# A change to a kernel

A Trainium2 kernel in Tile. Each change is traced through the code before it is run; then its result is given, and at the end why.

## The inputs

From the reference program:

~~~python
D_MODEL = 1024
BATCH = 1
SEQ = 256
DEPTH = 2
PLE_DIM = 256
HEAD_DIM = 64
DIFF_HEADS = 4
DSA_HEADS = 8
IDX_HEADS = 8
IDX_DIM = 64
TOPK_MAX = 256
N_GROUPS = 4
EXPERTS_PER_GROUP = 8
TOP_K_IN_GROUP = 2
D_EXPERT = 256
ROPE_THETA = 500000.0
ROT_DIM = HEAD_DIM // 4
Q_BLOCK = 128
LN_EPS = 1e-5
NEG_INF = -1e30
ALPHA = (2 * DEPTH) ** 0.25
BETA = (8 * DEPTH) ** -0.25
DIFF_WIDTH = DIFF_HEADS * 2 * HEAD_DIM
DSA_WIDTH = DSA_HEADS * HEAD_DIM
SPLIT_SIZES = (DIFF_WIDTH, DIFF_WIDTH, DIFF_WIDTH, DSA_WIDTH, DSA_WIDTH, DSA_WIDTH,
               IDX_HEADS * IDX_DIM, IDX_DIM, IDX_HEADS, D_MODEL, D_MODEL)
W_IN_COLS = sum(SPLIT_SIZES)
MLA_HEADS = 8
MLA_Q_RANK = 256
MLA_KV_RANK = 128
MLA_NOPE = 64
MLA_ROPE = 32
MLA_V = 64
MOBA_HEADS = 8
MOBA_HEAD_DIM = 64
MOBA_BLOCK = 256
MOBA_TOPK = 3
MOBA_Q_CHUNK = 32
RET_HEADS = 4
RET_QK_DIM = 64
RET_V_DIM = 128
RET_CHUNK = 128
RET_THETA = 10000.0
PARTIAL_ROPE_DIV = 4
ATTN_Q_BLOCK = 128
D_FF = 4 * D_MODEL
NORM_EPS = 1e-6
def setup_inputs(seed=0):
    out = dict(first_inputs(seed))
    for name, value in second_inputs(seed + 1).items():
        if name != "x":
            out[name + "_2"] = value
    return out
def setup_inputs(seed=0):
    import zlib
    import numpy as np
    out = dict(_drawn_inputs(seed))
    spreads = {}
    factors = {'diff_subln_g': 6.784,
     'b_route_group': 3.896,
     'b_route_expert': 4.376,
     'attn_norm_2': 2.962,
     'mla_q_norm_2': 8.0,
     'mla_kv_norm_2': 8.0,
     'ret_gn_w_2': 6.491,
     'ret_gn_b_2': 6.42,
     'final_norm_2': 7.451,
     'mlp_norm_2': 5.239}
    for name, (base, spread) in spreads.items():
        noise = np.random.default_rng([zlib.crc32(name.encode()), seed]).standard_normal(out[name].shape)
        drawn = base * np.exp(spread * noise) if base else spread * noise
        out[name] = __import__('jax').numpy.asarray(drawn.astype(out[name].dtype))
    for name, factor in factors.items():
        out[name] = (out[name] * factor).astype(out[name].dtype)
    return out
~~~

## The kernel

This version passes the check below. Parts that the changes do not touch are left out, as marked.

~~~python
import math
from collections import deque
from contextlib import ExitStack
import numpy as np
import concourse.bass as bass
import concourse.tile as tile
from concourse import mybir
from concourse._compat import with_exitstack
import concourse._compat as _compat
def _warn_once_fixed(msg, *args, **kwargs):
    kwargs.pop("level", None)
    pass
_compat.warn_once_per_call_stack = _warn_once_fixed
_compat.log.warn_once_per_call_stack = _warn_once_fixed
try:
    import concourse.bass as _b
    _b.log.warn_once_per_call_stack = _warn_once_fixed
except Exception:
    pass
FT = mybir.dt.float32
FR = mybir.dt.float32r
BF = mybir.dt.bfloat16
I32 = mybir.dt.int32
U32 = mybir.dt.uint32
AF = mybir.ActivationFunctionType
OP = mybir.AluOpType
AX = mybir.AxisListType
PSUM = bass.MemoryType.PSUM
D = 1024
S = 256
L1 = 2
L2 = 2
ALPHA = (2 * L1) ** 0.25
NEG = -1e30
SLOTS = 64
NE = 32
NSLOT = 37
W_SPLIT = {"dq": 0, "dk": 512, "dv": 1024, "sq": 1536, "sk": 2048, "sv": 2560,
           "iq": 3072, "ga": 3656, "gb": 4680}
C_ID, C_CM, C_I64, C_I8, C_SLOT, C_LT, C_INV, C_RT = 0, 128, 512, 576, 584, 585, 713, 721
RT_W = {"mla": 32, "moba": 16, "ret": 64}
C_DEC = C_RT + 4 * (32 + 16 + 64)
C_W = C_DEC + 1024
def rope_cols(name):
    o = C_RT
    for k, w in RT_W.items():
        if k == name:
            return o, w
        o += 4 * w
# ... lines 50 to 78 left out
GAINS = [("ln1_g", 8), ("ln1_b", 8), ("ln2_g", 8), ("ln2_b", 8), ("attn_norm_2", 8),
         ("mlp_norm_2", 8), ("mla_q_norm_2", 2), ("mla_kv_norm_2", 1)]
def gain_col(name, l):
    o = 0
    for n, w in GAINS:
        if n == name:
            return o + l * w
        o += 2 * w
N_GAIN = sum(2 * w for _, w in GAINS)
class Unit:
    def __init__(self, src, width, jobs):
        self.src, self.width, self.jobs = src, width, jobs
        self.raw = self.hi = self.lo = None
class Load:
    def __init__(self, key, parts):
        self.key, self.parts = key, parts
        self.raw = None
class Chunk:
    def __init__(self, name, xs, units, ns, on_done=None):
        self.name, self.xs, self.units, self.ns, self.on_done = name, xs, units, ns, on_done
        self.acc = None
        self.misc = False
        self.total = {}
        for u in units:
            for (kb, n, c0, w) in u.jobs:
                self.total[n] = self.total.get(n, 0) + 1
        self.seen = {}
def col_chunk(w, c0, width, nkb):
    units = []
    for k in range(0, nkb, 2):
        nk = min(2, nkb - k)
        src = w[k * 128:(k + nk) * 128, c0:c0 + width].rearrange("(i p) c -> p i c", p=128)
        units.append(Unit(src, nk * width, [(k + i, 0, i * width, width) for i in range(nk)]))
    return units
def row_units(w, nkb, width=1024):
    units = []
    for k in range(nkb):
        src = w[k * 128:(k + 1) * 128, :width]
        units.append(Unit(src, width, [(k, 0, 0, 512), (k, 1, 512, 512)]))
    return units
class Kern:
    def __init__(self, ctx, tc, a, out, dbg):
        self.ctx, self.tc, self.nc, self.a, self.out, self.dbg = ctx, tc, tc.nc, a, out, dbg
        self.live = 0
# ... lines 123 to 133 left out
        P = lambda n, b, **k: ctx.enter_context(tc.tile_pool(name=n, bufs=b, **k))
        self.pc = P("consts", 1)
        self.pa = P("arena", NSLOT)
        self.ps = P("small", 2)
        self.pacc = P("acc", 4, space=PSUM)
        self.pm = P("misc", 4, space=PSUM)
    def nm(self, s):
        self.uid += 1
        return f"{s}_{self.uid}"
    def alloc(self, name, shape=(128, 1024), dt=FT):
        self.live += 1
        self.peak = max(self.peak, self.live)
        if name != "w":
            self.pk[self.rawmax] = max(self.pk.get(self.rawmax, 0), self.live - self.nraw)
        assert self.live <= NSLOT, (name, self.live)
        return self.pa.tile(list(shape), dt, name=self.nm(name), tag="A")
    def free(self, n=1):
        self.live -= n
        assert self.live >= 0
    CLS = {"c15": ("ix_rl", "sm_p", "pT", "ix_sc", "ix_wk", "ix_M"),
           "c2": ("D", "re_sg", "ml_r"),
           "c1": ("m_DT", "m_sg", "m_t1", "m_h", "m_hT", "la_j", "da_j", "ikT", "lgS", "xt_t", "su_jk", "rt_posT")}
    CLS = {t: c for c, ts in CLS.items() for t in ts}
    NCLS = {"c15": 10, "c2": 4, "c1": 12}
    def sm(self, shape, dt=FT, tag=None, bufs=2):
        cls = "c2" if tag.startswith("rp") else self.CLS.get(tag)
        if cls:
            return self.ps.tile(list(shape), dt, name=self.nm(tag), tag=cls, bufs=self.NCLS[cls])
        return self.ps.tile(list(shape), dt, name=self.nm(tag), tag=tag, bufs=bufs)
    def psum(self, shape=(128, 512), name="m"):
        return self.pm.tile([128, 512], FT, name=self.nm(name), tag="m", bufs=4)
    def accum(self):
        return self.pacc.tile([128, 512], FT, name=self.nm("acc"), tag="acc", bufs=4)
    def pump(self):
        while self.load_pos < len(self.plan) and self.nraw < self.rawmax and self.live < NSLOT - 1:
            e = self.plan[self.load_pos]
            self.load_pos += 1
            self.nraw += 1
            e.raw = self.alloc("w")
            if isinstance(e, Unit):
                dst = e.raw[:, :e.width]
                if len(e.src.shape) == 3:
                    dst = dst.rearrange("p (i c) -> p i c", i=e.src.shape[1])
                self.nc.sync.dma_start(dst, e.src)
            else:
                for sl, src in e.parts:
                    self.nc.sync.dma_start(sl(e.raw), src)
    def take(self, key):
        e = self.plan[self.use_pos]
        assert isinstance(e, Load) and e.key == key, (key, e.key if isinstance(e, Load) else e.jobs)
        self.pump()
        assert e.raw is not None
        self.use_pos += 1
        self.split_pos = max(self.split_pos, self.use_pos)
        self.nraw -= 1
        return e.raw
    def split(self, e):
        e.hi = self.alloc("wh", dt=FR)
        e.lo = self.alloc("wl", dt=FR)
        w = e.width
        self.nc.scalar.activation(e.hi[:, :w], e.raw[:, :w], AF.Copy)
        self.nc.vector.tensor_tensor(e.lo[:, :w], e.raw[:, :w], e.hi[:, :w], op=OP.subtract)
        self.nraw -= 1
        self.free()
# ... lines 198 to 219 left out
        mm = self.nc.tensor.matmul
# ... lines 221 to 237 left out
    def queue(self, ch):
        for i, u in enumerate(ch.units):
            self.fq.append((ch, u, i == len(ch.units) - 1))
    def fill(self, n=1):
        for _ in range(n):
            if not self.fq:
                return
            ch, u, last = self.fq.popleft()
            while ch is None:
                u[0][u[1][0]] = self.take(u[1])
                ch, u, last = self.fq.popleft()
            self.emit_unit(ch, u)
            if last:
                self.done.add(ch.name)
                if ch.on_done:
                    ch.on_done(ch)
    def need(self, name):
        while name not in self.done:
            assert self.fq, name
            self.fill(1)
    def drain(self):
        while self.fq:
            self.fill(1)
    def rsqrt(self, out, v, w):
        nc = self.nc
        sh = self.sm([128, w], I32, "rs_i")
        t = self.sm([128, w], FT, "rs_t")
        q = self.sm([128, w], FT, "rs_q")
        nc.vector.tensor_scalar(sh, v.bitcast(I32), 1, None, op0=OP.logical_shift_right)
        nc.vector.tensor_scalar(out.bitcast(I32), sh, -1.0, float(0x5F3759DF), op0=OP.mult, op1=OP.add)
        for _ in range(3):
            nc.vector.tensor_tensor(t, out, out, op=OP.mult)
            nc.vector.tensor_tensor(q, t, v, op=OP.mult)
            nc.vector.tensor_scalar(q, q, -0.5, 1.5, op0=OP.mult, op1=OP.add)
            nc.vector.tensor_tensor(out, out, q, op=OP.mult)
    def split_evac(self, hi, lo, src):
        self.nc.scalar.activation(hi, src, AF.Copy)
        self.nc.vector.tensor_tensor(lo, src, hi, op=OP.subtract)
    def xT_from(self, tiles, cols=1024, g=None, b=None, fill=0):
# ... lines 277 to 329 left out
    def rope(self, v, nh, half, cc, ss):
        g = self.nc.gpsimd
        w = 2 * half
        t1 = self.sm([128, nh, w], FT, f"rp1_{nh}_{w}")
        t2 = self.sm([128, nh, w], FT, f"rp2_{nh}_{w}")
        g.tensor_tensor(t1, v[:, :, 0:w], cc[:, None, :].to_broadcast([128, nh, w]), op=OP.mult)
        g.tensor_tensor(t2[:, :, 0:half], v[:, :, half:w], ss[:, None, 0:half].to_broadcast([128, nh, half]), op=OP.mult)
        g.tensor_tensor(t2[:, :, half:w], v[:, :, 0:half], ss[:, None, half:w].to_broadcast([128, nh, half]), op=OP.mult)
        g.tensor_tensor(v[:, :, 0:w], t1, t2, op=OP.add)
    def softmax(self, ps, mask, tag, bufs=4):
        nc = self.nc
# ... lines 341 to 344 left out
        R = ((0, 128), (128, 384))
        for t, (a, b) in enumerate(R):
            nc.vector.tensor_tensor_reduce(out=p[:, a:b], in0=ps[:, a:b], in1=mask[:, a:b], scale=1.0,
                                           scalar=-3e38, op0=OP.add, op1=OP.max, accum_out=mx[:, t:t + 1])
        nc.vector.tensor_scalar(mx, mx, -1.0, None, op0=OP.mult)
        for t, (a, b) in enumerate(R):
            nc.scalar.activation(p[:, a:b], p[:, a:b], AF.Exp, bias=mx[:, t:t + 1], accum_out=su[:, t:t + 1])
        nc.vector.reciprocal(r, su)
        return p, r
    def scores(self, ps, qT, kT, rows):
        mm = self.nc.tensor.matmul
        mm(ps[:, 0:128], qT[rows, 0:128], kT[rows, 0:128], start=True, stop=True)
        mm(ps[:, 128:384], qT[rows, 128:256], kT[rows, 0:256], start=True, stop=True)
    def pT(self, p, eng):
        ps = self.psum()
        for i in range(3):
            self.nc.tensor.transpose(ps[:, i * 128:(i + 1) * 128], p[:, i * 128:(i + 1) * 128], self.ident)
        o = self.sm([128, 384], FT, "pT", 3)
        if eng == "act":
            self.nc.scalar.activation(o, ps[:, :384], AF.Copy)
        else:
            self.nc.vector.tensor_copy(o, ps[:, :384])
        return o
    def softmax_heads(self, nh, qk, v_of, mask, dstT, fills=(1, 1)):
        nc, mm = self.nc, self.nc.tensor.matmul
        st = {}
        def s0(h):
            ps = self.psum()
            qT, kT, rows = qk(h)
            self.scores(ps, qT, kT, rows)
            p, r = self.softmax(ps, mask, "sm_p")
            nc.vector.tensor_scalar(p[:, 0:128], p[:, 0:128], r[:, 0:1], None, op0=OP.mult)
            nc.vector.tensor_scalar(p[:, 128:384], p[:, 128:384], r[:, 1:2], None, op0=OP.mult)
            st[h] = p
        def s1(h):
            st[h] = self.pT(st[h], "act" if h % 2 else "dve")
        def s2(h):
            if h % 2 == 0:
                st["o"] = self.psum()
            o = st["o"]
            a = 64 * (h % 2)
            mm(o[a:a + 64, 0:256], v_of(h, 0), st[h][:, 0:256], start=True, stop=False)
            mm(o[a:a + 64, 128:256], v_of(h, 1), st[h][:, 256:384], start=False, stop=True)
            if h % 2 == 1:
                hi, lo = dstT(h // 2)
                self.split_evac(hi, lo, o[:, 0:256])
# ... lines 391 to 399 left out
    def layer_norm(self, r, eps):
        nc = self.nc
        out = []
        mv = self.sm([128, 2, 2], FT, "ln_mv")
        for t in range(2):
            st = self.sm([128, 2, 6], FT, "ln_st")
            for i in range(2):
                nc.vector.bn_stats(st[:, i, :], r[t][:, i * 512:(i + 1) * 512])
            nc.vector.bn_aggr(mv[:, t, :], st)
        ve = self.sm([128, 2], FT, "ln_ve")
        nc.vector.tensor_scalar(ve, mv[:, :, 1], eps, None, op0=OP.add)
        rs = self.sm([128, 2], FT, "ln_rs")
        self.rsqrt(rs, ve, 2)
        for t in range(2):
            nc.vector.tensor_scalar(r[t], r[t], mv[:, t, 0:1], rs[:, t:t + 1], op0=OP.subtract, op1=OP.mult)
        return r
    def affine(self, xh, key, tag):
        g = self.nc.gpsimd
        gb, bb = self.take(("vec", key + "_g")), self.take(("vec", key + "_b"))
        out = [self.alloc(tag) for _ in range(2)]
        for t in range(2):
            g.tensor_tensor(out[t], xh[t], gb, op=OP.mult)
            g.tensor_tensor(out[t], out[t], bb, op=OP.add)
        self.free(2)
        return out
    def rms_stats(self, x, width, eps):
        nc = self.nc
        ss = self.sm([128, 2], FT, "rm_ss")
        for t in range(2):
            junk = self.alloc("junk")
            nc.scalar.activation(junk[:, :width], x[t][:, :width], AF.Square, accum_out=ss[:, t:t + 1])
            self.free()
        ve = self.sm([128, 2], FT, "rm_ve")
        nc.vector.tensor_scalar(ve, ss, 1.0 / width, eps, op0=OP.mult, op1=OP.add)
        rs = self.sm([128, 2], FT, "rm_rs", 4)
        self.rsqrt(rs, ve, 2)
        return rs
    def tap(self, name, ap):
        if name in self.dbg:
            self.nc.gpsimd.dma_start(self.dbg[name], ap)
    def setup(self):
        nc, a = self.nc, self.a
        c = self.pc.tile([128, C_DEC], FT, name="cst")
        nc.scalar.dma_start(c[:, :512], a["consts"][:, :512])
        self.x = [self.alloc("x") for _ in range(2)]
        for t in range(2):
            nc.scalar.dma_start(self.x[t], a["x"][0, t * 128:(t + 1) * 128, :])
        nc.scalar.dma_start(c[:, 512:], a["consts"][:, 512:C_DEC])
        pos = self.pc.tile([128, 2], I32, name="pos")
        nc.scalar.dma_start(pos, a["positions"].rearrange("b (t p) -> p (b t)", p=128))
        self.gain = self.pc.tile([128, N_GAIN], FT, name="gain")
        nc.scalar.dma_start(self.gain, a["gains"])
        bc = lambda src, n: bass.AP(tensor=src.tensor, offset=src.offset, ap=[[0, 128], [1, n]])
        lp = self.alloc("lp", (128, 2, 4, 64))
        nc.scalar.dma_start(lp.rearrange("p l r c -> p (l r c)"), bc(a["diff_lambda"], 512))
        self.subg = self.pc.tile([128, 2, 128], FT, name="subg")
        nc.scalar.dma_start(self.subg.rearrange("p l c -> p (l c)"), bc(a["diff_subln_g"], 256))
        self.br = self.pc.tile([128, 2, 36], FT, name="br")
        nc.scalar.dma_start(self.br.rearrange("p l c -> p (l c)"), bc(a["b_route"], 72))
        wr = self.alloc("wr", (128, 576))
        nc.scalar.dma_start(wr, a["w_route"])
        self.wrh = self.pc.tile([128, 2, 8, 36], FR, name="wrh")
        self.wrl = self.pc.tile([128, 2, 8, 36], FR, name="wrl")
        wv = wr.rearrange("p (l k c) -> p l k c", l=2, k=8)
        self.ident = c[:, C_ID:C_ID + 128]
        self.cmask = c[:, C_CM:C_CM + 384]
        self.i64 = c[:, C_I64:C_I64 + 64]
        self.i8 = c[:, C_I8:C_I8 + 8]
        self.slotc = c[:, C_SLOT:C_SLOT + 1]
        self.cst = c
        self.pump()
        ang = self.sm([128, 2, 8], FT, "su_ang", 1)
        posf = self.sm([128, 2], FT, "su_pos", 1)
        nc.vector.tensor_copy(posf, pos)
        inv = c[:, C_INV:C_INV + 8]
        for t in range(2):
            nc.vector.tensor_scalar(ang[:, t, :], inv, posf[:, t:t + 1], None, op0=OP.mult)
        self.sincos(ang.rearrange("p t c -> p (t c)"))
        nc.vector.tensor_scalar(self.subg[:, 0], self.subg[:, 0], 1.0 - self.lam_init(0), None, op0=OP.mult)
        nc.vector.tensor_scalar(self.subg[:, 1], self.subg[:, 1], 1.0 - self.lam_init(1), None, op0=OP.mult)
        ll = self.sm([128, 2, 2], FT, "su_ll", 1)
        for l in range(2):
            for j in range(2):
                jk = self.sm([128, 64], FT, "su_jk", 2)
                nc.vector.scalar_tensor_tensor(jk, lp[:, l, 2 * j], 1.0, lp[:, l, 2 * j + 1], op0=OP.mult,
                                               op1=OP.mult, accum_out=ll[:, l, j:j + 1])
        le = self.sm([128, 2, 2], FT, "su_le", 1)
        nc.scalar.activation(le.rearrange("p a b -> p (a b)"), ll.rearrange("p a b -> p (a b)"), AF.Exp)
        self.nlam = self.pc.tile([128, 2], FT, name="nlam")
        nc.vector.tensor_tensor(self.nlam, le[:, :, 1], le[:, :, 0], op=OP.subtract)
        for l in range(2):
            nc.vector.tensor_scalar(self.nlam[:, l:l + 1], self.nlam[:, l:l + 1], self.lam_init(l), None,
                                    op0=OP.subtract)
        nc.scalar.activation(self.wrh, wv, AF.Copy)
        nc.vector.tensor_tensor(self.wrl, wv, self.wrh, op=OP.subtract)
        self.free(2)
        self.ltri = self.pc.tile([128, 128], BF, name="ltri")
        nc.vector.tensor_copy(self.ltri, c[:, C_LT:C_LT + 128])
        self.ones = self.pc.tile([128, 128], BF, name="ones")
        nc.vector.memset(self.ones, 1.0)
        self.esel = self.pc.tile([NE, NE, SLOTS], BF, name="esel")
        with_i = self.alloc("esel_i", (128, 1024))
        for i in range(2):
            nc.gpsimd.iota(with_i[:NE].rearrange("p (e s) -> p e s", e=16), pattern=[[1, 16], [0, 64]],
                           base=16 * i, channel_multiplier=-1, allow_small_or_imprecise_dtypes=True)
            nc.vector.tensor_scalar(self.esel[:, 16 * i:16 * i + 16, :],
                                    with_i[:NE].rearrange("p (e s) -> p e s", e=16), 0.0, None, op0=OP.is_equal)
        self.free()
    @staticmethod
    def lam_init(i):
        return 0.8 - 0.6 * math.exp(-0.3 * i)
    def sincos(self, ang):
        nc = self.nc
        n = 16
        T = lambda s: self.sm([128, n], FT, "sc_" + s, 1)
        ts, tt = nc.vector.tensor_scalar, nc.vector.tensor_tensor
        MAGIC = 12582912.0
        half_pi = math.pi / 2
        def parts(x):
            o, rest = [], x
            for bits in (10, 10, 11):
                e = math.floor(math.log2(rest)) if rest > 0 else 0
                q = 2.0 ** (e - bits + 1)
                v = math.floor(rest / q) * q
                o.append(v)
                rest -= v
            o.append(float(np.float32(rest)))
            return o
        r = T("r")
# ... lines 529 to 558 left out
        m1, m2, m3 = T("m1"), T("m2"), T("m3")
        ts(m1, q, 1.0, None, op0=OP.is_equal)
        ts(m2, q, 2.0, None, op0=OP.is_equal)
        ts(m3, q, 3.0, None, op0=OP.is_equal)
        tt(odd, m1, m3, op=OP.add)
        tt(sgs, m2, m3, op=OP.add)
# ... lines 565 to 579 left out
        self.cc1 = self.pc.tile([128, 2, 16], FT, name="cc1")
        self.ss1 = self.pc.tile([128, 2, 16], FT, name="ss1")
# ... lines 582 to 586 left out
    def vec(self, key, ap):
        src = bass.AP(tensor=ap.tensor, offset=ap.offset, ap=[[0, 128], [1, 1024]])
        return Load(("vec", key), [(lambda r: r, src)])
    def make_plan(self):
        a = self.a
# ... lines 592 to 659 left out
    def chunk(self, b, l, name, xs, ns=(0,), on_done=None):
        return Chunk(name, xs, self.ch[b, l, name], ns, on_done)
    def block1(self, l, g2=None, b2=None):
        nc, mm = self.nc, self.nc.tensor.matmul
# ... lines 664 to 674 left out
        def tok(names, width=1024):
            return [self.alloc(names) for _ in range(2)]
        def evac(dst, ch, w, eng, scale=1.0):
            for t in range(2):
                if eng[t] == "a":
                    nc.scalar.activation(dst[t], ch.acc[0, t][:, :w], AF.Copy, scale=scale)
                else:
                    nc.vector.tensor_copy(dst[t], ch.acc[0, t][:, :w])
        def d_iqa(ch):
            st["I"] = tok("iq")
            evac([st["I"][t][:, 0:292] for t in range(2)], ch, 292, "aa")
        def d_iqb(ch):
            I = st["I"]
            for t in range(2):
                nc.scalar.activation(I[t][:, 292:576], ch.acc[0, t][:, 0:284], AF.Copy)
                nc.vector.tensor_scalar(I[t][:, 640:648], ch.acc[0, t][:, 284:292], 8 ** -0.5, None, op0=OP.mult)
                self.rope(I[t][:, 0:576].rearrange("p (h d) -> p h d", d=64), 9, 8, self.cc1[:, t], self.ss1[:, t])
                nc.gpsimd.tensor_copy(I[t][:, 576:640], I[t][:, 512:576])
        def d_qk(name):
            def f(ch):
                tl = self.alloc(name, (128, 2, 512))
                evac([tl[:, t] for t in range(2)], ch, 512, "aa")
                for t in range(2):
                    self.rope(tl[:, t].rearrange("p (h d) -> p h d", d=64), 8, 8, self.cc1[:, t], self.ss1[:, t])
                st[name] = tl
            return f
        def d_v(name):
            def f(ch):
                tl = self.alloc(name, (128, 2, 512))
                evac([tl[:, t] for t in range(2)], ch, 512, "aa")
                st[name] = tl
            return f
        def d_g(name, n):
            def f(ch):
                if n == 0:
                    st[name] = tok(name)
                evac([st[name][t][:, 512 * n:512 * n + 512] for t in range(2)], ch, 512, "aa")
            return f
        C = lambda n, f: self.queue(self.chunk(1, l, n, xs, on_done=f))
# ... lines 714 to 726 left out
        I = st["I"]
        iqT = self.heads_T(I, 0, 4)
        ikT = self.sm([128, 1, 256], FT, "ikT", 1)
        self.heads_T(I, 512, 1, dst=ikT)
        sc = self.sm([128, 384], FT, "ix_sc", 1)
        wk = self.sm([128, 384], FT, "ix_wk", 1)
        RR = ((0, 128), (128, 384))
        pend = []
        def idx_fin(h, ps):
            rl = self.sm([128, 384], FT, "ix_rl", 2)
            nc.scalar.activation(rl, ps[:, :384], AF.Relu, scale=0.125)
            for t, (a, b) in enumerate(RR):
                w = I[t][:, 640 + h:641 + h]
                if h == 0:
                    nc.vector.tensor_scalar(sc[:, a:b], rl[:, a:b], w, None, op0=OP.mult)
                else:
                    nc.vector.scalar_tensor_tensor(sc[:, a:b], rl[:, a:b], w, sc[:, a:b], op0=OP.mult, op1=OP.add)
# ... lines 744 to 750 left out
        M = self.sm([128, 384], FT, "ix_M", 1)
# ... lines 752 to 768 left out
        H = {}
# ... lines 770 to 783 left out
        def a1(h):
            H[h] = self.pT(H[h], "act" if h % 2 else "dve")
        def a2(h):
            o = self.psum()
            aT = H[h]
            mm(o[:, 0:128], aT[:, 0:128], dv[:, 0, h * 128:(h + 1) * 128], start=True, stop=True)
            mm(o[:, 128:256], aT[:, 128:256], dv[:, 0, h * 128:(h + 1) * 128], start=True, stop=False)
            mm(o[:, 128:256], aT[:, 256:384], dv[:, 1, h * 128:(h + 1) * 128], start=False, stop=True)
            ov = o[:, :256].rearrange("p (t c) -> p t c", t=2)
            nc.vector.tensor_copy(o_sb[:, :, h * 128:(h + 1) * 128], ov)
            for t in range(2):
                jk = self.sm([128, 128], FT, "da_j", 2)
                nc.scalar.activation(jk, o[:, t * 128:(t + 1) * 128], AF.Square, accum_out=ss[:, t, h:h + 1])
# ... lines 797 to 836 left out
        def d_bd(n):
            def f(ch):
                for t in range(2):
                    ap = ga[t][:, 512 * n:512 * n + 512]
                    nc.vector.tensor_tensor(ap, ch.acc[0, t], ap, op=OP.mult)
            return f
        def d_bs(n):
            def f(ch):
                for t in range(2):
                    ap, bp = ga[t][:, 512 * n:512 * n + 512], gb[t][:, 512 * n:512 * n + 512]
                    nc.vector.tensor_tensor(bp, ch.acc[0, t], bp, op=OP.mult)
                    nc.vector.tensor_tensor(ap, ap, bp, op=OP.add)
            return f
# ... lines 850 to 862 left out
        def d_wo(n):
            def f(ch):
                for t in range(2):
                    sl = slice(512 * n, 512 * n + 512)
                    nc.vector.scalar_tensor_tensor(r[t][:, sl], x[t][:, sl], ALPHA, ch.acc[0, t], op0=OP.mult, op1=OP.add)
            return f
# ... lines 869 to 875 left out
        x1 = self.affine(xh, "ln1", "x1")
# ... lines 877 to 879 left out
    def moe(self, l, x1, x1s):
        nc, mm = self.nc, self.nc.tensor.matmul
        ts, tt = nc.vector.tensor_scalar, nc.vector.tensor_tensor
        self.rawmax = 17
        lgT = self.psum()
        jobs = []
        for kb in range(8):
            for w, xx in ((self.wrh, x1s[0]), (self.wrl, x1s[0]), (self.wrh, x1s[1])):
                jobs.append((w[:, l, kb, :], xx[kb]))
        for i, (w, xx) in enumerate(jobs):
            mm(lgT[:36, :256], w, xx, start=i == 0, stop=i == len(jobs) - 1)
        pr = self.take(("p",)) if False else None
        lgS = self.sm([36, 256], FT, "lgS", 1)
        nc.vector.tensor_copy(lgS, lgT[:36, :256])
        gt = [self.alloc("pg") for _ in range(2)]
        ptile = self.take(("p",))
        pv = ptile[:, :512].rearrange("p (t c) -> p t c", t=2)
        pT = self.psum()
        pTv = pT.rearrange("p (k t c) -> p k t c", k=2, t=2)
        ph = self.alloc("ph", (128, 2, 256), FR)
        pl = self.alloc("pl", (128, 2, 256), FR)
        for k in range(2):
            for t in range(2):
                nc.tensor.transpose(pTv[:, k, t, :], pv[:, t, k * 128:(k + 1) * 128], self.ident)
        self.split_evac(ph, pl, pT.rearrange("p (k c) -> p k c", k=2))
        self.free(1)
        lp = self.psum()
        for t in range(2):
            nc.tensor.transpose(lp[:, t * 36:(t + 1) * 36], lgS[:, t * 128:(t + 1) * 128], self.ident[:36, :36])
        def d_pg(n):
            def f(ch):
                for t in range(2):
                    nc.scalar.activation(gt[t][:, 512 * n:512 * n + 512], ch.acc[0, t], AF.Sigmoid)
            return f
        def d_pp(n):
            def f(ch):
                for t in range(2):
                    ap = gt[t][:, 512 * n:512 * n + 512]
                    tt(ap, ch.acc[0, t], ap, op=OP.mult)
            return f
# ... lines 920 to 922 left out
        for n in range(2):
            self.queue(self.chunk(1, l, f"pp{n}", pxs, on_done=d_pp(n)))
        sm = lambda shape, tag, dt=FT, bufs=1: self.sm(shape, dt, "rt_" + tag, bufs)
        lg = sm([128, 2, 36], "lg")
        tt(lg, lp[:, :72].rearrange("p (t c) -> p t c", t=2),
           self.br[:, None, l, :].to_broadcast([128, 2, 36]), op=OP.add)
        def smax(v, out):
            m = sm([128, 2], "m", bufs=2)
            nc.vector.tensor_reduce(m, v, axis=AX.X, op=OP.max)
            tt(out, v, m[:, :, None].to_broadcast([128, 2, 8]), op=OP.subtract)
            nc.scalar.activation(out.rearrange("p t c -> p (t c)"), out.rearrange("p t c -> p (t c)"), AF.Exp)
            nc.vector.tensor_reduce(m, out, axis=AX.X, op=OP.add)
            r = sm([128, 2], "rr", bufs=2)
            nc.vector.reciprocal(r, m)
            tt(out, out, r[:, :, None].to_broadcast([128, 2, 8]), op=OP.mult)
# ... lines 938 to 941 left out
        smax(gp, gpr)
        m8 = sm([128, 2, 8], "m8")
        mi = sm([128, 2, 8], "mi", U32)
        mf = sm([128, 2, 8], "mf")
        for t in range(2):
            nc.vector.max(m8[:, t, :], gpr[:, t, :])
            nc.vector.max_index(mi[:, t, :], m8[:, t, :], gpr[:, t, :])
        nc.vector.tensor_copy(mf, mi)
        ohg = sm([128, 2, 4], "ohg")
        tt(ohg, self.i8[:, None, 0:4].to_broadcast([128, 2, 4]), mf[:, :, 0:1].to_broadcast([128, 2, 4]), op=OP.is_equal)
        tmp = sm([128, 2, 4, 8], "tmp")
        for t in range(2):
            tt(tmp[:, t], lg[:, t, 4:36].rearrange("p (g e) -> p g e", g=4),
               ohg[:, t, :, None].to_broadcast([128, 4, 8]), op=OP.mult)
        el = sm([128, 2, 8], "el")
        nc.vector.tensor_reduce(el, tmp.rearrange("p t g e -> p t e g"), axis=AX.X, op=OP.add)
        epr = sm([128, 2, 8], "epr")
        smax(el, epr)
# ... lines 960 to 962 left out
        for t in range(2):
            nc.vector.max(e8[:, t, :], epr[:, t, :])
            nc.vector.max_index(ei[:, t, :], e8[:, t, :], epr[:, t, :])
        nc.vector.tensor_copy(ef, ei)
        sv = sm([128, 2], "sv")
        tt(sv, e8[:, :, 0], e8[:, :, 1], op=OP.add)
        nc.vector.reciprocal(sv, sv)
        tt(sv, sv, m8[:, :, 0], op=OP.mult)
        wv = sm([128, 2, 2], "wv")
        tt(wv, e8[:, :, 0:2], sv[:, :, None].to_broadcast([128, 2, 2]), op=OP.mult)
        oh = [sm([128, 2, 8], f"oh{i}") for i in range(2)]
        within = sm([128, 2, 8], "within")
        for i in range(2):
            tt(oh[i], self.i8[:, None, :].to_broadcast([128, 2, 8]), ef[:, :, i:i + 1].to_broadcast([128, 2, 8]), op=OP.is_equal)
        sel8 = sm([128, 2, 8], "sel8")
        tt(sel8, oh[0], oh[1], op=OP.add)
        tt(oh[0], oh[0], wv[:, :, 0:1].to_broadcast([128, 2, 8]), op=OP.mult)
        tt(oh[1], oh[1], wv[:, :, 1:2].to_broadcast([128, 2, 8]), op=OP.mult)
        tt(within, oh[0], oh[1], op=OP.add)
        comb = sm([128, 2, 4, 8], "comb")
        sel = sm([128, 2, 4, 8], "sel")
        for t in range(2):
            og = ohg[:, t, :, None].to_broadcast([128, 4, 8])
            tt(comb[:, t], within[:, t, None, :].to_broadcast([128, 4, 8]), og, op=OP.mult)
            tt(sel[:, t], sel8[:, t, None, :].to_broadcast([128, 4, 8]), og, op=OP.mult)
        combf = comb.rearrange("p t g e -> p t (g e)")
        self.comb = combf
        ch_ = sm([128, 2, 32], "combh", FR)
        cl_ = sm([128, 2, 32], "combl", FR)
        self.split_evac(ch_, cl_, combf)
        selb = sm([128, 2, 32], "selb", BF)
        self.tap(f"comb{l}", combf)
        nc.vector.tensor_copy(selb, sel.rearrange("p t g e -> p t (g e)"))
        self.fill(8)
        pp = self.psum()
        mm(pp[:, 0:32], self.ltri, selb[:, 0, :], start=True, stop=True)
        mm(pp[:, 32:64], self.ones, selb[:, 0, :], start=True, stop=False)
        mm(pp[:, 32:64], self.ltri, selb[:, 1, :], start=False, stop=True)
        mm(pp[:, 64:96], self.ones, selb[:, 0, :], start=True, stop=False)
        mm(pp[:, 64:96], self.ones, selb[:, 1, :], start=False, stop=True)
        posm = sm([128, 2, 32], "posm")
        nc.vector.scalar_tensor_tensor(posm, pp[:, 0:64].rearrange("p (t e) -> p t e", t=2), 1.0,
                                       sel.rearrange("p t g e -> p t (g e)"), op0=OP.add, op1=OP.mult)
        nc.vector.tensor_scalar(posm, posm, -1.0, None, op0=OP.add)
        self.posm = posm
        self.cnt = sm([128, 32], "cnt")
        nc.vector.tensor_copy(self.cnt, pp[:, 64:96])
        self.fill(2)
        pt_ = self.psum()
        for t in range(2):
            nc.tensor.transpose(pt_[:32, t * 128:(t + 1) * 128], posm[:, t, :], self.ident)
        posT = sm([32, 256], "posT", BF)
        nc.scalar.activation(posT, pt_[:32, :256], AF.Copy)
        xh = [self.alloc("x1h", (128, 8, 128), FR) for _ in range(2)]
        xl = [self.alloc("x1l", (128, 8, 128), FR) for _ in range(2)]
        for t in range(2):
            v = x1[t].rearrange("q (p j) -> q j p", j=8)
            nc.scalar.activation(xh[t], v, AF.Copy)
            nc.vector.tensor_tensor(xl[t], v, xh[t], op=OP.subtract)
        self.drain()
        self.free(2)
        self.free(4)
        for t in range(2):
            nc.vector.scalar_tensor_tensor(gt[t], x1[t], ALPHA, gt[t], op0=OP.mult, op1=OP.add)
        y = {(n, t): self.accum() for n in range(2) for t in range(2)}
        blk = {}
        def gather(b):
            Dm = self.sm([128, 2, 4, SLOTS], FR, "D", 2)
            tt(Dm, posm[:, :, 4 * b:4 * b + 4, None].to_broadcast([128, 2, 4, SLOTS]),
               self.i64[:, None, None, :].to_broadcast([128, 2, 4, SLOTS]), op=OP.is_equal)
            xg = [self.alloc("xg", (128, 4, 256)) for _ in range(2)]
            for f2 in range(4):
                ps = self.psum()
                for f in range(2):
                    fb = 2 * f2 + f
                    i = 0
                    for t in range(2):
                        dr = Dm[:, t].rearrange("p e s -> p (e s)")
# ... lines 1041 to 1047 left out
                else:
                    nc.scalar.activation(dst, src, AF.Copy)
            ps = self.psum()
            for pr_ in range(2):
                i = 0
# ... lines 1053 to 1062 left out
        P = {}
        def s_gu(i):
# ... lines 1065 to 1067 left out
            W = {(n, e, q): self.take(("exp", n, e, q)) for e in (e0, e0 + 1) for n in ("g", "u") for q in range(2)}
            self.pump()
            G = self.psum()
            for fb in range(8):
                q, j = divmod(fb, 4)
                for k, n in enumerate(("g", "u")):
                    for ee in range(2):
                        mm(G[64 * ee:64 * ee + 64, 256 * k:256 * k + 256],
# ... lines 1076 to 1084 left out
        def s_act(i):
            G, cs, W2 = P[i]
            sg = self.sm([128, 256], FT, "m_sg", 2)
            nc.scalar.activation(sg, G[:, :256], AF.Sigmoid)
            t1 = self.sm([128, 256], FT, "m_t1", 2)
            nc.vector.scalar_tensor_tensor(t1, G[:, :256], cs, sg, op0=OP.mult, op1=OP.mult)
            h = self.sm([128, 256], FT, "m_h", 2)
            tt(h, G[:, 256:512], t1, op=OP.mult)
            dps = self.psum()
            mm(dps[:, :256], self.esel[:, 2 * i:2 * i + 2, :].rearrange("p e s -> p (e s)"), posT, start=True, stop=True)
            DT = self.sm([128, 256], FR, "m_DT", 3)
            ts(DT, dps[:, :256], self.slotc, None, op0=OP.is_equal)
            P[i] = (h, W2, DT)
        def s_tr(i):
            h, W2, DT = P[i]
            ps = self.psum()
            for j in range(2):
                nc.tensor.transpose(ps[:, j * 128:(j + 1) * 128], h[:, j * 128:(j + 1) * 128], self.ident)
            hT = self.sm([128, 2, 128], FT, "m_hT", 2)
            nc.scalar.activation(hT, ps[:, :256].rearrange("p (j s) -> p j s", j=2), AF.Copy)
            P[i] = (hT, W2, DT)
        def s_down(i):
            hT, W2, DT = P[i]
            oh_ = self.alloc("oh", dt=FR)
            ol_ = self.alloc("ol", dt=FR)
            for n in range(2):
                ps = self.psum()
                for j in range(2):
                    for ee in range(2):
                        mm(ps[64 * ee:64 * ee + 64, :], hT[:, j, 64 * ee:64 * ee + 64],
                           W2[2 * i + ee, j][:, 512 * n:512 * n + 512], start=j == 0, stop=j == 1,
                           skip_group_check=True)
                sl = slice(512 * n, 512 * n + 512)
                self.split_evac(oh_[:, sl], ol_[:, sl], ps)
            self.free(4)
            P[i] = (oh_, ol_, DT)
        def s_scat(i):
            oh_, ol_, DT = P.pop(i)
            for n in range(2):
                sl = slice(512 * n, 512 * n + 512)
                for t in range(2):
                    mm(y[n, t], DT[:, t * 128:(t + 1) * 128], oh_[:, sl], start=i == 0, stop=False)
                    mm(y[n, t], DT[:, t * 128:(t + 1) * 128], ol_[:, sl], start=False, stop=i == 15)
            self.free(2)
        gather(0)
        for i in range(18):
            if i < 16:
                s_gu(i)
                s_act(i)
            if 0 <= i - 1 < 16:
                s_down(i - 1)
            if i < 16:
                s_tr(i)
            if i % 2 == 0 and i // 2 + 1 < 8:
                gather(i // 2 + 1)
            if 0 <= i - 1 < 16:
                s_scat(i - 1)
        self.free(4)
        for n in range(2):
            for t in range(2):
                sl = slice(512 * n, 512 * n + 512)
                tt(gt[t][:, sl], y[n, t], gt[t][:, sl], op=OP.add)
        self.free(2)
        self.tap(f"r{l}", gt[0])
        self.xhat = self.layer_norm(gt, 1e-5)
    def block2(self, l):
        nc, mm = self.nc, self.nc.tensor.matmul
        ts, tt = nc.vector.tensor_scalar, nc.vector.tensor_tensor
        self.done = set()
        st = {}
        self.rawmax = 5
        ga_ = self.gain[:, gain_col("attn_norm_2", l):gain_col("attn_norm_2", l) + 8]
        if l == 0:
            g2 = self.gain[:, gain_col("ln2_g", 1):gain_col("ln2_g", 1) + 8]
            b2 = self.gain[:, gain_col("ln2_b", 1):gain_col("ln2_b", 1) + 8]
            gg = self.sm([128, 8], FT, "b2_g", 1)
            bb = self.sm([128, 8], FT, "b2_b", 1)
            tt(gg, g2, ga_, op=OP.mult)
            tt(bb, b2, ga_, op=OP.mult)
            xs = self.xT_from(self.xhat, g=gg, b=bb)
            self.x = self.affine(self.xhat, "ln2", "x")
            self.free(2)
        else:
            xs = self.xT_from(self.x, g=ga_)
        x = self.x
        rs = self.rms_stats(x, 1024, 1e-6)
        def evac(dst, ch, w, n=0):
            for t in range(2):
                nc.scalar.activation(dst[t], ch.acc[n, t][:, :w], AF.Copy, scale=rs[:, t:t + 1])
        def tables(name, t):
            o, w = rope_cols(name)
            b = o + 2 * w * t
            return self.cst[:, b:b + w], self.cst[:, b + w:b + 2 * w]
        def d_lat(ch):
            tl = self.alloc("lat", (128, 2, 512))
            st["lat"] = tl
            evac([tl[:, t, :416] for t in range(2)], ch, 416)
            ss = self.sm([128, 2, 2], FT, "la_ss")
            for t in range(2):
                jk = self.sm([128, 256], FT, "la_j", 2)
                nc.scalar.activation(jk, tl[:, t, 0:256], AF.Square, accum_out=ss[:, t, 0:1])
                jk = self.sm([128, 256], FT, "la_j", 2)
                nc.scalar.activation(jk[:, :128], tl[:, t, 256:384], AF.Square, accum_out=ss[:, t, 1:2])
            ve = self.sm([128, 2, 2], FT, "la_ve")
            ts(ve[:, :, 0], ss[:, :, 0], 1.0 / 256, 1e-6, op0=OP.mult, op1=OP.add)
# ... lines 1190 to 1196 left out
        def d_qk(name, tab, half, nh=8):
            def f(ch):
                tl = self.alloc(name, (128, 2, 512))
                evac([tl[:, t] for t in range(2)], ch, 512)
                for t in range(2):
                    cc, sn = tables(tab, t)
                    self.rope(tl[:, t].rearrange("p (h d) -> p h d", h=nh), nh, half, cc, sn)
                st[name] = tl
            return f
        def d_v(name):
            def f(ch):
                tl = self.alloc(name, (128, 2, 512))
                evac([tl[:, t] for t in range(2)], ch, 512)
                st[name] = tl
            return f
        def d_g(b, n):
            def f(ch):
                if n == 0:
                    st[f"g{b}"] = [self.alloc("gate") for _ in range(2)]
                evac([st[f"g{b}"][t][:, 512 * n:512 * n + 512] for t in range(2)], ch, 512)
            return f
        C = lambda n, f, xx=xs, ns=(0,): self.queue(self.chunk(2, l, n, xx, ns, f))
# ... lines 1219 to 1230 left out
        for n in range(2):
            def d_qu(ch, n=n):
                for t in range(2):
                    dst = qa[t].rearrange("p h d -> p (h d)")[:, 384 * n:384 * n + 384]
                    nc.scalar.activation(dst, ch.acc[0, t][:, :384], AF.Copy, scale=lrs[:, t, 0:1])
            self.queue(Chunk(f"qu{n}", cq, units[n:n + 1], (0,), d_qu))
        def d_kv(ch):
            for t in range(2):
                for n in range(2):
                    src = ch.acc[n, t].rearrange("p (h d) -> p h d", h=4)
                    nc.scalar.activation(ka[t][:, 4 * n:4 * n + 4, 0:64], src[:, :, 0:64], AF.Copy, scale=lrs[:, t, 1:2])
                    ts(va[:, t].rearrange("p (h d) -> p h d", h=8)[:, 4 * n:4 * n + 4, :], src[:, :, 64:128],
                       lrs[:, t, 1:2], None, op0=OP.mult)
                nc.gpsimd.tensor_copy(ka[t][:, :, 64:96], lat[:, t, None, 384:416].to_broadcast([128, 8, 32]))
                cc, sn = tables("mla", t)
                self.rope(qa[t][:, :, 64:96], 8, 16, cc, sn)
# ... lines 1247 to 1267 left out
        obl = self.alloc("obl", (128, 4, 256), FR)
        self.softmax_heads(8, lambda h: (mqT[:, h // 2, :], mkT[:, h // 2, :], slice(64 * (h % 2), 64 * (h % 2) + 64)),
                           lambda h, kt: mv[:, kt, h * 64:(h + 1) * 64], self.cmask,
                           lambda pr: (obh[:, pr, :], obl[:, pr, :]))
        self.free(3)
        qT = [self.heads_T([qa[t].rearrange("p h d -> p (h d)") for t in range(2)], 384 * i, 4, rows=96, step=96,
# ... lines 1274 to 1278 left out
        oal = self.alloc("oal", (128, 4, 256), FR)
        self.softmax_heads(8, lambda h: (qT[h // 4][:, h % 4, :], kT[h // 4][:, h % 4, :], slice(0, 96)),
                           lambda h, kt: va[:, kt, h * 64:(h + 1) * 64], self.cmask,
                           lambda pr: (oah[:, pr, :], oal[:, pr, :]))
# ... lines 1283 to 1291 left out
        H = {}
        def r0(h):
            ps = self.psum()
            rows = slice(64 * (h % 2), 64 * (h % 2) + 64)
            q, k = rT[:, h // 2, :], rT[:, 2 + h // 2, :]
            mm(ps[:, 0:256], k[rows, 0:128], q[rows, 0:256], start=True, stop=True)
            mm(ps[:, 256:384], k[rows, 128:256], q[rows, 128:256], start=True, stop=True)
            p = self.sm([128, 384], FT, "pT", 3)
            dh = dec[:, 256 * h:256 * h + 256]
            nc.vector.scalar_tensor_tensor(p[:, 0:256], ps[:, 0:256], 0.125, dh, op0=OP.mult, op1=OP.mult)
            nc.vector.scalar_tensor_tensor(p[:, 256:384], ps[:, 256:384], 0.125, dh[:, 0:128], op0=OP.mult, op1=OP.mult)
            H[h] = p
        def r1(h):
            o = self.psum()
            p = H[h]
            vs = lambda kt: rv[:, kt, h * 128:(h + 1) * 128]
            mm(o[:, 0:128], p[:, 0:128], vs(0), start=True, stop=True)
            mm(o[:, 128:256], p[:, 128:256], vs(0), start=True, stop=False)
            mm(o[:, 128:256], p[:, 256:384], vs(1), start=False, stop=True)
            nc.scalar.activation(ro[:, :, h * 128:(h + 1) * 128], o[:, :256].rearrange("p (t c) -> p t c", t=2), AF.Copy)
            for t in range(2):
                nc.vector.bn_stats(stt_[:, t, h, :], o[:, t * 128:(t + 1) * 128])
# ... lines 1314 to 1353 left out
        G = [st[f"g{b}"] for b in range(3)]
# ... lines 1355 to 1359 left out
        def d_b(b, n):
            def f(ch):
                for t in range(2):
                    sl = slice(512 * n, 512 * n + 512)
                    tt(G[b][t][:, sl], ch.acc[0, t], G[b][t][:, sl], op=OP.mult)
                    if b:
                        tt(G[0][t][:, sl], G[0][t][:, sl], G[b][t][:, sl], op=OP.add)
            return f
# ... lines 1368 to 1376 left out
        def d_wo(n):
            def f(ch):
                for t in range(2):
                    sl = slice(512 * n, 512 * n + 512)
                    tt(x[t][:, sl], ch.acc[0, t], x[t][:, sl], op=OP.add)
            return f
# ... lines 1383 to 1390 left out
        U = {}
        dn = None
        cur = {}
        def d_up(c):
            def f(ch):
                v = self.alloc("u", (128, 2, 512))
                for t in range(2):
                    rl_ = self.sm([128, 512], FT, "ml_r", 2)
                    nc.scalar.activation(rl_, ch.acc[0, t], AF.Relu, scale=r2[:, t:t + 1])
                    tt(v[:, t], rl_, rl_, op=OP.mult)
                U[c] = v
            return f
# ... lines 1403 to 1425 left out
    def finish(self):
        nc = self.nc
        x = self.x
        rs = self.rms_stats(x, 1024, 1e-6)
        fg = self.take(("vec", "final"))
        for t in range(2):
            nc.vector.scalar_tensor_tensor(x[t], x[t], rs[:, t:t + 1], fg, op0=OP.mult, op1=OP.mult)
            nc.sync.dma_start(self.out[0, t * 128:(t + 1) * 128, :], x[t])
@with_exitstack
def hybrid_kernel(ctx: ExitStack, tc: tile.TileContext, a: dict, out: bass.AP, dbg: dict, stop=None):
    K = Kern(ctx, tc, a, out, dbg)
# ... lines 1437 to 1448 left out
_INS = ["x", "p", "positions", "w_in", "diff_lambda", "diff_subln_g", "w_branch_diff", "w_branch_dsa", "w_out",
# ... lines 1450 to 1452 left out
def host_arrays(inputs):
    arrays = {n: np.ascontiguousarray(inputs[n]) for n in _INS}
    arrays["consts"] = host_consts()
    cols = []
    for n, w in GAINS:
        cols.append(np.asarray(inputs[n]).reshape(2 * w, 128))
    arrays["gains"] = np.ascontiguousarray(np.concatenate(cols, 0).T)
    wr = np.concatenate([np.asarray(inputs["w_route_group"]), np.asarray(inputs["w_route_expert"])], axis=2)
    arrays["w_route"] = np.ascontiguousarray(wr.reshape(2, 8, 128, 36).transpose(2, 0, 1, 3).reshape(128, 576))
    arrays["b_route"] = np.ascontiguousarray(
        np.concatenate([np.asarray(inputs["b_route_group"]), np.asarray(inputs["b_route_expert"])], axis=1))
    return arrays
def kernel(**inputs):
# ... lines 1466 to 1471 left out
    for name, arr in host_arrays(inputs).items():
        arrays[f"in_{name}_dram"] = arr
        aps[name] = nc.dram_tensor(f"in_{name}_dram", arr.shape, _mybir.dt.from_np(arr.dtype), kind="ExternalInput").ap()
    out = nc.dram_tensor("out_0_dram", (1, S, D), _mybir.dt.float32, kind="ExternalOutput").ap()
# ... lines 1476 to 1480 left out
~~~

## The check

Each version is built for the chip and then run in the instruction-level simulator with its race detector on. The run must end, and the outputs must be finite and agree with the reference within bounds. A version can fail by a data race, a semaphore race, a deadlock, NaN or inf, wrong values, a read of memory that it has not written, or a refusal by the build. The simulator fills memory that was never written with NaN and refuses most reads of bytes that still belong to an earlier tile. Tile gives a tile its slot at its first write; tiles of one tag take their slots in the order in which the code first writes them, while other ready work may be reordered; a deadlock over slots is found when the kernel is built.

## Change 1, to the kernel above

~~~diff
--- before.py
+++ after.py
@@ -464,7 +464,8 @@
         self.ident = c[:, C_ID:C_ID + 128]
         self.cmask = c[:, C_CM:C_CM + 384]
         self.i64 = c[:, C_I64:C_I64 + 64]
-        self.i8 = c[:, C_I8:C_I8 + 8]
+        self.i8 = c[:, C_I64:C_I64 + 8]
+        self.i32 = c[:, C_I64:C_I64 + 32]
         self.slotc = c[:, C_SLOT:C_SLOT + 1]
         self.cst = c
         self.pump()
@@ -1007,6 +1008,7 @@
         self.posm = posm
         self.cnt = sm([128, 32], "cnt")
         nc.vector.tensor_copy(self.cnt, pp[:, 64:96])
+        self.overflow_list()
         self.fill(2)
         pt_ = self.psum()
         for t in range(2):
@@ -1140,6 +1142,7 @@
             if 0 <= i - 1 < 16:
                 s_scat(i - 1)
         self.free(4)
+        self.overflow(l, x1, gt)
         for n in range(2):
             for t in range(2):
                 sl = slice(512 * n, 512 * n + 512)
@@ -1147,6 +1150,85 @@
         self.free(2)
         self.tap(f"r{l}", gt[0])
         self.xhat = self.layer_norm(gt, 1e-5)
+    def overflow_list(self):
+        nc = self.nc
+        sm = lambda shape, tag, dt=FT: self.sm(shape, dt, "ov_" + tag, 1)
+        over = sm([128, 32], "over")
+        nov = sm([128, 1], "nov")
+        nc.vector.tensor_scalar(over, self.cnt, float(SLOTS), None, op0=OP.is_gt)
+        nc.vector.tensor_reduce(nov, over, axis=AX.X, op=OP.add)
+        rank = sm([128, 32], "rank")
+        nc.vector.tensor_scalar(rank, self.i32, -1.0, 32.0, op0=OP.mult, op1=OP.add)
+        nc.vector.tensor_tensor(rank, rank, over, op=OP.mult)
+        m8 = sm([128, 8], "m8")
+        nc.vector.max(m8, rank)
+        self.ov_id = sm([128, 8], "id")
+        nc.vector.tensor_scalar(self.ov_id, m8, -1.0, 32.0, op0=OP.mult, op1=OP.add)
+        nc.vector.tensor_scalar(self.ov_id, self.ov_id, 31.0, None, op0=OP.min)
+        self.ov_i = sm([128, 16], "int", I32)
+        nc.vector.tensor_copy(self.ov_i[:, 0:8], self.ov_id)
+        nc.vector.tensor_copy(self.ov_i[:, 8:9], nov)
+        self.ov_comb = sm([128, 2, 32], "comb")
+        nc.vector.scalar_tensor_tensor(self.ov_comb, self.posm, float(SLOTS), self.comb, op0=OP.is_ge, op1=OP.mult)
+    def overflow(self, l, x1, y):
+        nc, mm, tc, a = self.nc, self.nc.tensor.matmul, self.tc, self.a
+        E = mybir.EngineType
+        n_over = nc.values_load(self.ov_i[0:1, 8:9], min_val=0, max_val=8)
+        def body(i, xT):
+            eid = nc.values_load(self.ov_i[0:1, bass.ds(i, 1)], engines=[E.SP], min_val=0, max_val=31)
+            one = self.sm([128, 32], FT, "ov_one", 1)
+            nc.vector.tensor_scalar(one, self.i32, self.ov_id[:, bass.ds(i, 1)], None, op0=OP.is_equal)
+            col = self.sm([128, 2], FT, "ov_col", 2)
+            for t in range(2):
+                jk = self.sm([128, 32], FT, "ov_jk", 2)
+                nc.vector.scalar_tensor_tensor(jk, one, 1.0, self.ov_comb[:, t, :], op0=OP.mult, op1=OP.mult,
+                                               accum_out=col[:, t:t + 1])
+            W = {}
+            for nme, wt in (("g", a["w_exp_gate"]), ("u", a["w_exp_up"])):
+                wv = wt[l].rearrange("g e (q j p) f -> (g e) p q j f", p=128, j=4)
+                for q in range(2):
+                    W[nme, q] = self.alloc("ovw", (128, 4, 256))
+                    nc.sync.dma_start(W[nme, q], wv[bass.ds(eid, 1), :, q].rearrange("o p j f -> (o p) j f"))
+            wv = a["w_exp_down"][l].rearrange("g e (j p) d -> (g e) j p d", p=128)
+            for j in range(2):
+                W["d", j] = self.alloc("ovw")
+                nc.sync.dma_start(W["d", j], wv[bass.ds(eid, 1), j].rearrange("o p d -> (o p) d"))
+            for t in range(2):
+                G = self.psum()
+                for k, nme in enumerate(("g", "u")):
+                    for kb in range(8):
+                        mm(G[:, 256 * k:256 * k + 256], xT[kb // 4][:, kb % 4, t * 128:(t + 1) * 128],
+                           W[nme, kb // 4][:, kb % 4, :], start=kb == 0, stop=kb == 7)
+                sg = self.sm([128, 256], FT, "m_sg", 2)
+                nc.scalar.activation(sg, G[:, :256], AF.Sigmoid)
+                t1 = self.sm([128, 256], FT, "m_t1", 2)
+                nc.vector.scalar_tensor_tensor(t1, G[:, :256], col[:, t:t + 1], sg, op0=OP.mult, op1=OP.mult)
+                h = self.sm([128, 256], FT, "m_h", 2)
+                nc.vector.tensor_tensor(h, G[:, 256:512], t1, op=OP.mult)
+                ps = self.psum()
+                for j in range(2):
+                    nc.tensor.transpose(ps[:, j * 128:(j + 1) * 128], h[:, j * 128:(j + 1) * 128], self.ident)
+                hT = self.sm([128, 2, 128], FT, "m_hT", 2)
+                nc.scalar.activation(hT, ps[:, :256].rearrange("p (j s) -> p j s", j=2), AF.Copy)
+                for n in range(2):
+                    o = self.psum()
+                    for j in range(2):
+                        mm(o, hT[:, j, :], W["d", j][:, 512 * n:512 * n + 512], start=j == 0, stop=j == 1)
+                    sl = slice(512 * n, 512 * n + 512)
+                    nc.vector.tensor_tensor(y[t][:, sl], o, y[t][:, sl], op=OP.add)
+            self.free(6)
+        with tc.If(n_over > 0):
+            xT = [self.alloc("ovx", (128, 4, 256)) for _ in range(2)]
+            for k in range(0, 8, 2):
+                ps = self.psum()
+                v = ps.rearrange("p (k t c) -> p k t c", k=2, t=2)
+                for j in range(2):
+                    for t in range(2):
+                        nc.tensor.transpose(v[:, j, t, :], x1[t][:, (k + j) * 128:(k + j + 1) * 128], self.ident)
+                nc.scalar.activation(xT[k // 4][:, k % 4:k % 4 + 2, :], ps.rearrange("p (k c) -> p k c", k=2), AF.Copy)
+            with tc.For_i(0, n_over) as i:
+                body(i, xT)
+            self.free(2)
     def block2(self, l):
         nc, mm = self.nc, self.nc.tensor.matmul
         ts, tt = nc.vector.tensor_scalar, nc.vector.tensor_tensor
~~~

### Trace

1. The diff, in order.
 - `self.i8` moves from `C_I8` (576) to `C_I64` (512), 8 columns. `self.i32` is new: 32 columns at 512 of `c`.
 - `self.overflow_list()` goes after the `cnt` copy and before `self.fill(2)`.
 - `self.overflow(l, x1, gt)` goes after `self.free(4)` and before the `y` adds.
 - `overflow_list` has eight small tiles (tags `ov_over`, `ov_nov`, `ov_rank`, `ov_m8`, `ov_id`, `ov_int`, `ov_comb`, bufs 1) and reads `cnt`, `posm`, `comb`.
 - `overflow` has register loads, an `If`, a `For_i`, two `ovx` and six `ovw` arena tiles, PSUM tag `m`, and tags `ov_one`, `ov_col`, `ov_jk`, `m_sg`, `m_t1`, `m_h`, `m_hT`. It adds into `gt`.
 (Correction of the count: seven tags are listed, and there are seven tiles.)

2. Do the constants hold what the new names need? `self.i64` is compared with `posm` in `gather` by `is_equal`, over 64 slots, so its columns must be 0..63. The first 8 and first 32 columns are then 0..7 and 0..31. `C_I64 + 32` = 544, below 576. The scalar-queue DMA `c[:, 512:]` writes these bytes in `setup` before any reader. `host_consts` is not printed, but the slot comparison of the passing code needs that ramp.

3. Is the list right? Suppose `cnt` exceeds 64 at experts 3 and 20. `over` is 1 there. `rank` = (32 - e) * over gives 29 and 12. `max` returns 29, 12, 0, ..., 0. `ov_id` becomes 3, 20, 32, ..., and `min` 31 bounds the rest. `nov` = 2. Columns 0:8 and 8:9 of `ov_i` are written; 9:16 are never written, and the reads are column 8 and column i with i < `n_over`. With 256 tokens choosing two experts each there are 512 choices, and an overflowing expert takes at least 65, so at most 7 overflow. Both `max_val=8` and the eight slots of `max` suffice. With none, `nov` = 0.

4. Is `ov_comb` the exact complement of the slots? `posm` is (count + 1) * sel - 1, hence -1 where unselected. `gather` and the `DT` match take positions 0..63 through `is_equal`; `is_ge` 64 keeps the others. No token is counted twice or dropped. `self.comb` and `self.posm` are both written before the call, and shapes are [128, 2, 32] on both sides. The bufs-1 tags come round once more at layer 1, after layer 0's readers, in code order. No later tile within the layer needs one of those slots.

5. Is `x1` still intact in `overflow`? Its last previous reader was `scalar_tensor_tensor(gt[t], x1[t], ALPHA, ...)`. The arena count: `free(2)` and `free(4)` after `drain` match `ph`/`pl` and the split x1 tiles; `free(4)` after the expert loop matches `xh`, `xl`; `free(2)` after the `y` adds then matches `x1`. So the count already holds x1 past the call, and the new reads extend the tile's true life to a point still covered by it.

6. Can the arena run out and the build deadlock? After the `free(4)`: x1 2, `gt` 2, and at most `rawmax` 17 prefetched loads, 21 in all. The `ovx` tiles give 23 and six `ovw` give 29, under 37. The body is traced once, ends with `self.free(6)`, and `self.free(2)` follows. Nothing in the body calls `pump`, `take` or `fill`, so no prefetched tile is first written inside the branch and read outside.

7. PSUM: do the four `acc` tiles `y` conflict with the new work? They stay unread until after the branch, while all new PSUM tiles use tag `m`, 4 buffers; 4 + 4 banks is all eight. In the body, one t needs `G`, `ps`, then `o` twice; each is evacuated without waiting for a later tile. At trip t=1 the slots of t=0 have finished readers. No cycle.

8. Accumulation groups in `G`: k=0 runs kb 0..7 to its stop into columns 0:256, then k=1 starts in columns 256:512 of the same bank. The Trainium skill's PSUM page says a first matmul clears the bank's written-bits but not the data. The first group is complete, so its values stay. `o` has start at j=0 and stop at j=1. In the transposes nothing accumulates.

9. Layouts. `xT[k // 4][:, k % 4:k % 4 + 2, :]`: k=0 fills rows 0:2 of tile 0, k=2 rows 2:4, k=6 rows 2:4 of tile 1. Each is [128, 2, 256] against `ps` viewed as (2, 256). The column is t*128 + token. Feature kb*128 + p matches the weight view (q j p) with q = kb//4, j = kb%4. The down view (j p) matches `hT[:, j, :]`, whose partition is feature j*128 + p. Output is [128 tokens, 512], added to `y[t][:, sl]`. The routing weight `col[:, t:t+1]` is per token, matching token partitions. The math is g * sigmoid(g) * u * weight, as in `s_act`.

10. Branch and loop order. `n_over` is read from SBUF written by VectorE long before; `eid` is loaded for SP and used by SP DMAs only. The two loads are tracked as accesses of `ov_i`. On the second trip the six DMAs rewrite `ovw` slots read by the first trip's matmuls; the default back edge drains and barriers all engines. When `n_over` is 0, `gt` and the earlier data stay untouched, and no tile written only in the branch is read after it.

11. Operands. `self.ov_id[:, bass.ds(i, 1)]` is a [P, 1] fp32 pointer scalar with a register offset. The Trainium skill does not say whether a pointer scalar may take one; nothing printed forbids it. GpSimd receives no new compute operand. PSUM writes are fp32, and each vector instruction has at most one PSUM tensor input. The DMA source `[ds(eid, 1), :, q]` has 128 partitions by 4 by 256, equal to `W[nme, q]`; eid ≤ 31 stays in 32 experts.

12. Space. Small tiles add 128 + 4 + 128 + 32 + 32 + 64 + 256 = 644 bytes, then `ov_one` 128, `ov_col` 16, `ov_jk` 256: 1044 bytes before padding. The arena is 151552 and the classes c15, c2, c1 about 35840; constants are near 16000. That leaves roughly 9 KiB for the other small tags, many in omitted lines, so the full total cannot be formed.

13. Weighing. No race, wrong index or slot cycle was found. The riskiest new access is the late read of `x1` in the branch, closed by the arena count whose `self.free(2)` for x1 comes after `overflow`. Residual risks are a build refusal, over the register-offset scalar or the extra 1 KiB. The forecast is a pass.

Verdict before the run: it passes the check (chance of passing: 72 in 100).

### Result

The version passed the check.

## Why change 1 passed

A near version deadlocked:

~~~text
DeadlockException: Deadlock detected!
Tile ovx_1095_4675 (needed by I-4674, BassTileConditionalBlock from kernel.py::1223) is waiting for a slot of tag 'A' of pool 'arena' (bufs=37); only 21 of that tag's slots are held (by pg_548_2347, pg_549_2348, w_1051_4491, w_1052_4493, w_1053_4495, w_1054_4497, w_1055_4499, w_1067_4540, w_1068_4542, w_1069_4544, w_1070_4546, w_1071_4548, w_1073_4583, w_1074_4585, w_1075_4587, w_1076_4589, w_1077_4591, w_1078_4593, w_1079_4595, x1_544_2314, x1_545_2315), but this control-flow block can't start until as many are free as its body uses.
If the tiles on a line above must be live at the same time, raise bufs= for their tag or give some of them another tag.
[cut]
~~~

From that version to this one (the hunks that bear on the fault; one other is left out):

~~~diff
--- before.py
+++ after.py
@@ -1218,22 +1218,16 @@
                     nc.vector.tensor_tensor(y[t][:, sl], o, y[t][:, sl], op=OP.add)
             self.free(6)
-        def level(i, xT):
-            if i == 512 // (SLOTS + 1):
-                return
-            with tc.If(n_over > i):
-                if i == 0:
-                    xT = [self.alloc("ovx", (128, 4, 256)) for _ in range(2)]
-                    for k in range(0, 8, 2):
-                        ps = self.psum()
-                        v = ps.rearrange("p (k t c) -> p k t c", k=2, t=2)
-                        for j in range(2):
-                            for t in range(2):
-                                nc.tensor.transpose(v[:, j, t, :], x1[t][:, (k + j) * 128:(k + j + 1) * 128], self.ident)
-                        nc.scalar.activation(xT[k // 4][:, k % 4:k % 4 + 2, :], ps.rearrange("p (k c) -> p k c", k=2), AF.Copy)
+        with tc.If(n_over > 0):
+            xT = [self.alloc("ovx", (128, 4, 256)) for _ in range(2)]
+            for k in range(0, 8, 2):
+                ps = self.psum()
+                v = ps.rearrange("p (k t c) -> p k t c", k=2, t=2)
+                for j in range(2):
+                    for t in range(2):
+                        nc.tensor.transpose(v[:, j, t, :], x1[t][:, (k + j) * 128:(k + j + 1) * 128], self.ident)
+                nc.scalar.activation(xT[k // 4][:, k % 4:k % 4 + 2, :], ps.rearrange("p (k c) -> p k c", k=2), AF.Copy)
+            with tc.For_i(0, n_over) as i:
                 body(i, xT)
-                level(i + 1, xT)
-                if i == 0:
-                    self.free(2)
-        level(0, None)
+            self.free(2)
     def block2(self, l):
         nc, mm = self.nc, self.nc.tensor.matmul
~~~

The place most likely to break is the arena, tag `A`, when the branch is entered. The rule comes from the message: a control-flow block "can't start until as many are free as its body uses". The same message counts 21 slots held: two `pg`, seventeen `w` and two `x1`. With `bufs=37`, 16 are free.

In this version `with tc.If(n_over > 0):` holds two `ovx` tiles. `with tc.For_i(0, n_over) as i:` traces `body(i, xT)` once, with four `ovw` tiles for gate and up and two for down. That is 2 + 6 = 8 arena tiles, at most 8 of the 16 free slots, however many trips run.

The near version called `level(i + 1, xT)` inside its own `If`, until `i == 512 // (SLOTS + 1)`, which is 7. Seven bodies were nested in the outer block: 7 × 6 + 2 = 44 tile allocations. `self.free(6)` only lowers a Python counter, so the assert on `self.live` never saw this. The message does not print the block's demand, but with 16 slots free it must have been above 16. One body's six tiles with the two `ovx` tiles make 8 and would have fitted, so the count took in nested bodies. The held `w` tiles are prefetches for later code, so waiting could not release enough. The line that prevents this is the `For_i` line.

On a chip. No chip run of this version is shown, and a pass in the simulator leaves that open.

The trace in hindsight. The forecast was right. Step 6 decided it: 2 + 2 + 17 = 21 held, matching the message's list, then 23 and 29 under 37, with "The body is traced once".

Step 1 first counted eight small tiles in `overflow_list`, which is false; its own correction to seven is right, and step 12 sums seven. 

Step 6 counted live tiles and did not state the rule that slots for all of the block's new arena tiles must be free at entry; its numbers satisfy that rule too. Step 13 named the late read of `x1` as the riskiest access, while the near version failed on block entry.

The result settles the build doubts of steps 11 and 12: the register-offset scalar was accepted and the space sufficed in this build. Step 2 rested on the unprinted `host_consts`, and step 12 on unprinted small tags. Whether the check's inputs make `n_over` positive is not printed, so the pass does not show that the loop body ran.

To carry over. When allocations move into a Tile `If` while prefetched tiles hold slots of their tag, count the new tiles of that tag that the whole block uses, nested bodies included, against the slots free at entry; a live-tile counter in the Python code does not show this.
